# A change to a kernel

A Trainium2 kernel in Tile. Each change is traced through the code before it is run; then its result is given, and at the end why.

## The inputs

From the reference program:

~~~python
D_MODEL = 1024
BATCH = 1
SEQ = 2048
DEPTH = 1
N_Q_HEADS = 8
N_KV_HEADS = 2
HEAD_DIM = 64
WINDOW = 128
ATTN_BLOCK = WINDOW
ROPE_THETA = 10000.0
MLSTM_HEADS = 4
MLSTM_HEAD_DIM = 128
MLSTM_CHUNK = 64
CONV_WIDTH = 4
D_FF = -(-8 * D_MODEL // (3 * 256)) * 256
NORM_EPS = 1e-6
ATTN_Q_WIDTH = N_Q_HEADS * HEAD_DIM
ATTN_KV_WIDTH = N_KV_HEADS * HEAD_DIM
MLSTM_WIDTH = MLSTM_HEADS * MLSTM_HEAD_DIM
IN_SPLIT_SIZES = (ATTN_Q_WIDTH, ATTN_KV_WIDTH, ATTN_KV_WIDTH,
                  MLSTM_WIDTH, MLSTM_WIDTH, MLSTM_WIDTH, MLSTM_WIDTH,
                  MLSTM_HEADS, MLSTM_HEADS, D_MODEL, D_MODEL)
IN_WIDTH = sum(IN_SPLIT_SIZES)
kernel_name = 'hybrid_swa_sink_mlstm_gated_block'
~~~

The reference program's inputs, by name, type and shape:

~~~text
x: float32 [1, 2048, 1024]
c: float32 [1, 1024]
positions: int32 [1, 2048]
w_ada: float32 [1, 1024, 6144]
b_ada: float32 [1, 6144]
g_pre_mix: float32 [1, 1024]
g_post_mix: float32 [1, 1024]
w_in: float32 [1, 1024, 4872]
b_if: float32 [1, 8]
conv_w: float32 [1, 4, 1024]
conv_b: float32 [1, 1024]
attn_sinks: float32 [1, 8]
mlstm_norm_w: float32 [1, 512]
w_branch_attn: float32 [1, 512, 1024]
w_branch_mlstm: float32 [1, 512, 1024]
w_out: float32 [1, 1024, 1024]
g_pre_ffn: float32 [1, 1024]
g_post_ffn: float32 [1, 1024]
w_ffn_gate: float32 [1, 1024, 2816]
w_ffn_up: float32 [1, 1024, 2816]
w_ffn_down: float32 [1, 2816, 1024]
~~~

## The kernel

This version passes the check below. Parts that the changes do not touch are left out, as marked.

~~~python
import math
from contextlib import ExitStack
import numpy as np
import concourse.bass as bass
import concourse.tile as tile
from concourse import mybir
from concourse.masks import make_identity
F32 = mybir.dt.float32
F32R = mybir.dt.float32r
I32 = mybir.dt.int32
U32 = mybir.dt.uint32
AF = mybir.ActivationFunctionType
# ... lines 13 to 15 left out
P = 128
S = 2048
D = 1024
KD = D // P
TB = 512
NT = TB // P
NBLK = S // TB
FF = 2816
NFF = FF // P
T2 = 1024
# ... lines 26 to 28 left out
MH, MD = 4, 128
# ... lines 30 to 40 left out
PI = math.pi
def _parts(value, bits):
    out, rest = [], value
    for b in bits:
        if b is None:
            out.append(float(np.float32(rest)))
            break
        e = math.floor(math.log2(abs(rest))) if rest else 0
        q = 2.0 ** (e - b + 1)
        part = math.floor(rest / q) * q
        out.append(part)
        rest -= part
    return out
def decoder_block(ctx: ExitStack, tc: tile.TileContext, a: dict, out: bass.AP, dbg=None):
    nc = tc.nc
    V, A, G, T = nc.vector, nc.scalar, nc.gpsimd, nc.tensor
    x_d = a["x"][0]
    w_in = a["w_in"][0]
    p1, p1k = ExitStack(), ExitStack()
    const = ctx.enter_context(tc.tile_pool(name="const", bufs=1))
    const.tile([P, 8], F32, name="const_end")
    small = ctx.enter_context(tc.tile_pool(name="small", bufs=2))
    small.tile([P, 8], F32, name="small_end", bufs=1)
    wpool = ctx.enter_context(tc.tile_pool(name="wpool", bufs=2))
    hpool = ctx.enter_context(tc.tile_pool(name="hpool", bufs=1))
# ... lines 66 to 73 stand in the diff
    def nm(s):
        uid[0] += 1
        return f"{s}{uid[0]}"
    def acc_tile():
        return ps_acc.tile([P, 512], F32, tag="acc", name=nm("acc"))
    def mix_tile():
        return ps_mix.tile([P, 512], F32, tag="mix", name=nm("mix"))
    def tx(shape, dtype=F32):
        return tpool.tile(shape, dtype, tag="tx", name=nm("tx"), bufs=6)
    def tm(shape, dtype=F32):
        return mpool.tile(shape, dtype, tag="tm", name=nm("tm"), bufs=9)
    def big(shape, dtype=F32):
        t = bpool.tile([P, 2048], dtype, tag="big", name=nm("big"))
        return t.rearrange("p (k c) -> p k c", k=shape[0])
    w_ada = a["w_ada"][0]
    def load_x(src, big, i):
        xb = big([2, D])
        nc.sync.dma_start(xb, src[i * 256:(i + 1) * 256, :].rearrange("(t p) c -> p t c", p=P))
        return xb
    def load_ada(c0, n):
        kn = 2048 // n
        raws = {0: [], 1: []}
        for k0 in range(0, KD, 4):
            for part in (0, 1):
                if k0 % kn == 0:
                    raws[part].append(big([kn, n]))
# ... lines 100 to 102 left out
    x_first = [load_x(x_d, big, 0)]
# ... lines 104 to 116 left out
    x_first.append(load_x(x_d, big, 1))
# ... lines 118 to 125 left out
    ada_raws = {c0: load_ada(c0, n) for c0, n, _ in ADA[:ADA_AHEAD[0]]}
# ... lines 127 to 137 left out
    V.tensor_scalar(cneg, mt_prev, NEG, None, op0=ALU.mult)
# ... lines 139 to 160 left out
    now = [0.0]
    streams = []
    def mm(o, lhsT, rhs, start, stop, resumed=False):
        n = int(np.prod(rhs.shape[1:]))
        now[0] += max(110.0, n * 0.422) if rhs.dtype == F32R else max(218.0, n * 1.7)
        T.matmul(o, lhsT=lhsT, rhs=rhs, start=start, stop=stop, skip_group_check=resumed)
    def transpose(o, i):
        now[0] += 110.0
# ... lines 169 to 186 stand in the diff
    def finish(sts):
        for st in sts:
            while not st[2]:
                now[0] = max(now[0], min(q[0] for q in streams))
                tick()
    RAWC = KD * 264
    def raw_tile(shape):
        n = int(np.prod(shape))
        t = wpool.tile([P, RAWC], F32, tag="raw", name=nm("raw"))
        return t[:, :n].rearrange("p (k c) -> p k c", k=shape[0])
    def split_tile(name):
        return wpool.tile([P, 1024], F32R, tag="split", name=nm(name), bufs=4)
    def split(src, shape, pair_heads=False, eng=V):
# ... lines 200 to 203 left out
        if pair_heads:
            for k in range(shape[0]):
# ... lines 206 to 208 left out
                eng.tensor_tensor(lk, sv, hk.bitcast(F32), op=ALU.subtract)
        else:
            A.copy(hv, src)
            eng.tensor_tensor(lv, src, hv.bitcast(F32), op=ALU.subtract)
        return hv, lv
    class Raw:
        def __init__(self, load):
            self.load, self.tile, self.left = load, None, 0
    class Piece:
        def __init__(self, raw, view, shape, mms, pair_heads=False):
# ... lines 219 to 221 left out
    def mm3(ps, l, r, first, last):
        mm(ps, l[0], r[0], first, False)
        mm(ps, l[0], r[1], False, False)
        mm(ps, l[1], r[0], False, last)
    def raw_cols(w, nk, c0, n):
        def load():
            t = raw_tile([nk, n])
            nc.sync.dma_start(t, w[:, c0:c0 + n].rearrange("(k p) c -> p k c", p=P))
            return t
        return Raw(load)
    def raw_rows(w, k0, nk, c0):
        def load():
            t = raw_tile([nk, 512])
            nc.sync.dma_start(t, w[k0 * P:(k0 + nk) * P, c0:c0 + 512].rearrange("(k p) c -> p k c", p=P))
            return t
        return Raw(load)
# ... lines 238 to 250 left out
    def token_group(srcs, nk, n, lhs, evac, pair_heads=False, stagger=1):
# ... lines 252 to 254 left out
        def make(si, k0, kc):
            def mms(wt):
                if not acc:
                    acc.extend(acc_tile() for _ in range(NT))
                held.append((wt, k0, kc))
                if len(srcs) - stagger <= si < len(srcs) - 1:
                    return
                for t in range(NT):
                    for w_, k0_, kc_ in held:
                        for j in range(kc_):
                            kk = k0_ + j
                            mm3(acc[t][:, :n], lhs(kk, t), (w_[0][:, j, :], w_[1][:, j, :]), kk == 0, kk == nk - 1)
# ... lines 267 to 271 left out
        for si, (raw, view, k0, kc) in enumerate(srcs):
            yield Piece(raw, view, [kc, n], make(si, k0, kc), pair_heads)
    def srcs_rows(w, nk, c0):
        for k0 in range(0, nk, 4):
            kn = min(4, nk - k0)
# ... lines 277 to 279 left out
    def run(items, between):
        items = list(items)
        pieces = [p for p in items if isinstance(p, Piece)]
        raws = []
        for p in pieces:
            if p.raw not in raws:
                raws.append(p.raw)
        nload = nsplit = 0
        done = 0
        def advance():
            nonlocal nload, nsplit
            while True:
                alive = sum(1 for r in raws[max(0, nload - 3):nload] if r.left)
                if nload < len(raws) and alive < 2:
                    between.get(nload, lambda: None)()
                    raws[nload].tile = raws[nload].load()
                    nload += 1
                    continue
                if nsplit < len(pieces) and nsplit < done + 2 and pieces[nsplit].raw.tile is not None:
# ... lines 299 to 305 left out
        for it in items:
            if not isinstance(it, Piece):
                it()
                continue
            for _ in it.mms(it.wt):
                tick()
            tick()
# ... lines 313 to 320 left out
    gg_m = mpool.tile([P, D], F32, name="gg_m")
    gg_f_d = tc.dram_tile([P, D], F32, name="gg_f_d")
    def ada_tail(acc, part, ch, kind):
        c0 = part * D + ch * 256
        ps = mix_tile()
        if kind in ("scale", "shift"):
            for j in range(2):
                mm(ps[:, j:j + 1], acc[:, j * P:(j + 1) * P], ones[:, 0:1], True, True)
            for j in range(2):
                t = ch * 2 + j
                if kind == "scale":
                    dst, g = (s1, "g_pre_mix") if part == 1 else (s2, "g_pre_ffn")
                    V.scalar_tensor_tensor(dst[:, t:t + 1], ps[:, j:j + 1], b1[:, part * 8 + t:part * 8 + t + 1],
                                           col(g, t), op0=ALU.add, op1=ALU.mult)
                else:
                    dst = sh1 if part == 0 else sh2
                    V.tensor_tensor(dst[:, t:t + 1], ps[:, j:j + 1], col("b_ada", part * 8 + t), op=ALU.add)
        else:
            g = "g_post_mix" if part == 2 else "g_post_ffn"
            gb = tx([P, 256])
            nc.sync.dma_start(gb, a[g][:, ch * 256:(ch + 1) * 256].to_broadcast([P, 256]))
            mm(ps[:, :256], ones, acc, True, True)
            if part == 2:
                V.tensor_tensor(gg_m[:, ch * 256:(ch + 1) * 256], ps[:, :256], gb, op=ALU.mult)
# ... lines 345 to 354 left out
    def ada_first(c0, n, raws, on_pe):
        t0, nt = c0 // P, n // P
        acc = [tm([P, n]) for _ in range(2)]
        pt = mix_tile()
# ... lines 359 to 367 left out
        for part in (0, 1):
            r = 1 if part in on_pe else P
            for j in range(nt):
                mm(pt[:, part * 8 + j:part * 8 + j + 1], acc[part][:r, j * P:(j + 1) * P], ones[:r, 0:1], True, True)
        V.tensor_tensor(sh1[:, t0:t0 + nt], pt[:, :nt], col("b_ada", t0, nt), op=ALU.add)
        V.tensor_tensor(s1[:, t0:t0 + nt], pt[:, 8:8 + nt], b1[:, 8 + t0:8 + t0 + nt], op=ALU.add)
        V.tensor_tensor(s1[:, t0:t0 + nt], s1[:, t0:t0 + nt], col("g_pre_mix", t0, nt), op=ALU.mult)
    def ada_stream(parts, gap):
        for part, kind in parts:
            for ch in range(4):
                c0 = part * D + ch * 256
                acc = small.tile([P, 256], F32, tag="acc_ada", name=nm("acc_ada"), bufs=1)
                for k0 in range(0, KD, 2):
                    raw = tx([P, 2, 256])
                    nc.sync.dma_start(raw, w_ada[:, c0:c0 + 256].rearrange("(p k) c -> p k c", k=KD)[:, k0:k0 + 2, :])
                    ada_terms(acc, raw, k0, 2)
                    yield gap
                if kind == "gate":
                    br = tx([1, 256])
                    nc.sync.dma_start(br, a["b_ada"][:, c0:c0 + 256])
                    V.tensor_tensor(acc[0:1, :], acc[0:1, :], br, op=ALU.add)
                    yield gap
                ada_tail(acc, part, ch, kind)
                yield gap
    def rsqrt_of_sumsq(ss, n, r=None):
        ms = small.tile([P, 4], F32, tag="ms", name=nm("ms"), bufs=4)
        V.tensor_scalar(ms[:, :n], ss, 1.0 / D, EPS, op0=ALU.mult, op1=ALU.add)
        if r is None:
            r = small.tile([P, 4], F32, tag="rs", name=nm("rs"), bufs=6)
# ... lines 397 to 399 left out
    def hprep(key, src, big, s_c, sh_c, first=False):
# ... lines 401 to 404 left out
        xbs = x_first if first else [load_x(src, big, i) for i in range(2)]
        for i in range(2):
            xb = xbs[i]
            ss = small.tile([P, 4], F32, tag="ss", name=nm("ss"), bufs=4)
            for t in range(2):
                for hf in range(2):
                    junk = tx([P, 512])
                    A.activation(junk, xb[:, t, hf * 512:(hf + 1) * 512], AF.Square, accum_out=ss[:, 2 * hf + t:2 * hf + t + 1])
            V.tensor_tensor(ss[:, 0:2], ss[:, 0:2], ss[:, 2:4], op=ALU.add)
            r = rsqrt_of_sumsq(ss[:, 0:2], 2)
            for t in range(2):
# ... lines 416 to 419 left out
                xs.append(xb[:, t, :])
        yield L_X
        for k in range(KD):
            ps = mix_tile()
            for t in range(NT):
                transpose(ps[:, t * P:(t + 1) * P], xs[t][:, k * P:(k + 1) * P])
            A.activation(hi[:, k, :], ps, AF.Identity, scale=s_c[:, k:k + 1], bias=sh_c[:, k:k + 1])
            v = tx([P, 512])
            A.activation(v, ps, AF.Identity, scale=s_c[:, k:k + 1], bias=sh_c[:, k:k + 1])
# ... lines 429 to 435 stand in the diff
                st["ss"] = small.tile([P, 8], F32, tag="ss8", name=nm("ss8"), bufs=2)
                st["keep"] = keep([NT, 512])
# ... lines 438 to 447 stand in the diff
            sx = small.tile([P, 2], F32, tag="sx", name=nm("sx"), bufs=4)
# ... lines 449 to 454 stand in the diff
                else:
# ... lines 456 to 461 stand in the diff
        for hf in range(2):
# ... lines 463 to 469 stand in the diff
    x1 = [tc.dram_tile([TB, D], F32, name=f"x1_{b}") for b in range(NBLK)]
    def rope_tables(b):
        def t_():
            return tx([P, NT, 32])
        y, t1, t2, fr = t_(), t_(), t_(), t_()
        V.tensor_tensor(y, inv_freq.unsqueeze(1).to_broadcast([P, NT, 32]),
                        pos[:, b * NT:(b + 1) * NT].unsqueeze(2).to_broadcast([P, NT, 32]), op=ALU.mult)
        MAG = 1.5 * 2.0 ** 23
        def rnd(dst, src, step, scale=None):
            if scale is None:
                V.tensor_scalar(dst, src, MAG * step, None, op0=ALU.add)
            else:
                V.tensor_scalar(dst, src, scale, MAG * step, op0=ALU.mult, op1=ALU.add)
            V.tensor_scalar(dst, dst, -MAG * step, None, op0=ALU.add)
        first = True
        for e in (20, 8):
            rnd(t1, y, 2.0 ** e)
            V.tensor_tensor(y, y, t1, op=ALU.subtract)
# ... lines 488 to 493 left out
            rnd(t2, t1, 1.0, scale=fa * sc)
            V.scalar_tensor_tensor(t2, t1, fa * sc, t2, op0=ALU.mult, op1=ALU.subtract)
            if first:
                V.tensor_copy(fr, t2)
            else:
                V.tensor_tensor(fr, fr, t2, op=ALU.add)
            V.scalar_tensor_tensor(fr, t1, fb * sc, fr, op0=ALU.mult, op1=ALU.add)
            V.scalar_tensor_tensor(fr, t1, fc * sc, fr, op0=ALU.mult, op1=ALU.add)
            first = False
        rnd(t1, fr, 1.0)
        V.tensor_tensor(fr, fr, t1, op=ALU.subtract)
        p1, p2, p3 = _parts(2.0 * PI, (12, 12, None))
        def reduce_(z):
            rnd(t1, z, 1.0, scale=1.0 / (2.0 * PI))
            for p_ in (p1, p2, p3):
                V.scalar_tensor_tensor(z, t1, -p_, z, op0=ALU.mult, op1=ALU.add)
# ... lines 510 to 514 left out
        V.scalar_tensor_tensor(t2, y, -1.0, y, op0=ALU.mult, op1=ALU.min)
        sin = small.tile([P, NT, 32], F32, tag="sin", name=nm("sin"), bufs=1)
        cos = small.tile([P, NT, 32], F32, tag="cos", name=nm("cos"), bufs=1)
        A.activation(sin, y, AF.Sin)
        A.activation(cos, t2, AF.Sin, bias=half_pi[:, 0:1])
# ... lines 520 to 522 left out
    vat = kvp.tile([P, NT + 1, P], F32, name="vat")
    vmt = kvp.tile([P, NT, MH, MD + 1], F32, name="vmt")
    for t in range(NT):
# ... lines 526 to 528 left out
    gt = kvp.tile([P, NT, 36], F32, name="gt")
# ... lines 530 to 536 left out
    def c_tile(n):
        C[n] = kvp.tile([P, MH, MD + 1], F32, tag="cst", name=nm("cst"), bufs=3)
        return C[n]
    hp0 = hprep(0, x_d[0:TB, :], big, s1, sh1, first=True)
    next(hp0)
    tables = {}
    def first_h(c0, n, on_pe):
        ada_first(c0, n, ada_raws[c0], on_pe)
        for _ in range(n // P):
            next(hp0)
    w_ba = a["w_branch_attn"][0]
    w_bm = a["w_branch_mlstm"][0]
    def block(b):
        R = {}
        def lhs_h(kk, t):
            return tuple(p_[:, kk, t * P:(t + 1) * P] for p_ in H[b])
        def rhs_h(kk):
            return tuple(p_[:, kk, :] for p_ in H[b])
        def big_of(key, dtype=F32):
            if key not in R:
                R[key] = big([4, TB], dtype)
            return R[key]
        def rope(ps, heads, t):
# ... lines 560 to 573 left out
            V.tensor_tensor(yy[:, :, 0, :], yy[:, :, 0, :], zz[:, :, 0, :], op=ALU.subtract)
            (G if heads == HKV else V).tensor_tensor(yy[:, :, 1, :], yy[:, :, 1, :], zz[:, :, 1, :], op=ALU.add)
            return y
        def q_stream(t, y):
            yield L_ROPE
            qth, qtl = big_of("qth", F32R), big_of("qtl", F32R)
            pt = mix_tile()
            for j in range(GQ):
                transpose(pt[:, j * P:(j + 1) * P], y[:, j * P:(j + 1) * P])
            pv = pt.rearrange("p (j t) -> p j t", j=GQ)
            hi = qth[:, :, t * P:(t + 1) * P]
            A.activation(hi, pv, AF.Copy, scale=HD ** -0.5)
            V.scalar_tensor_tensor(qtl[:, :, t * P:(t + 1) * P], pv, HD ** -0.5, hi.bitcast(F32), op0=ALU.mult, op1=ALU.subtract)
        R["qk"] = []
        def evac_q(t, ps):
            R["qk"].append(spawn(q_stream(t, rope(ps, HQ, t))))
        yield from token_group(srcs_rows(w_in, KD, C_Q), KD, 512, lhs_h, evac_q, pair_heads=True)
        def carry():
            if b > 0:
                V.tensor_copy(kth[:, :P], kth[:, TB:TB + P].bitcast(F32))
# ... lines 594 to 599 stand in the diff
            nc.sync.dma_start(raw[:, :, 256:], w_in[:, C_IF:C_IF + 8].rearrange("(k p) c -> p k c", p=P))
            return raw
        def k_stream(t, y):
            yield L_ROPEK
            pt = mix_tile()
            transpose(pt[:, :P], y)
            hi = kth[:, (t + 1) * P:(t + 2) * P]
            A.copy(hi, pt[:, :P])
            V.tensor_tensor(ktl[:, (t + 1) * P:(t + 2) * P], pt[:, :P], hi.bitcast(F32), op=ALU.subtract)
        def evac_kv(t, ps):
# ... lines 610 to 612 left out
            R["qk"].append(spawn(k_stream(t, rope(ps, HKV, t))))
        raw_kv = Raw(load_kv)
        yield from token_group([(raw_kv, (lambda r, j=j: r[:, j:j + 2, :]), j, 2) for j in range(0, KD, 2)], KD, 264, lhs_h, evac_kv)
        def gates():
            fv = gt[:, :, 32:36]
            e_, u_, d_, l_, n_ = [small.tile([P, NT, 4], F32, tag=f"sp{i}", name=nm("sp"), bufs=1) for i in range(5)]
# ... lines 619 to 623 left out
            V.tensor_tensor(d_, e_, d_, op=ALU.subtract)
            V.reciprocal(n_, u_)
            V.tensor_tensor(d_, d_, n_, op=ALU.mult)
            V.tensor_tensor(l_, l_, d_, op=ALU.add)
            V.scalar_tensor_tensor(fv, fv, 0.0, l_, op0=ALU.min, op1=ALU.subtract)
            yield L_GATE
            pg = mix_tile()
            for t in range(NT):
# ... lines 632 to 637 left out
            for t in range(NT):
# ... lines 639 to 643 left out
            V.tensor_tensor(rw[0:4, :], ig, bc_, op=ALU.subtract)
            V.tensor_tensor(rw[32:36, :], bc_, mrow[:, 1:], op=ALU.subtract)
            V.tensor_scalar(rw[64:68, :], mrow[:, 1:], -1.0, None, op0=ALU.mult)
            sm = small.tile([MH, 8], F32, tag="sm", name=nm("sm"), bufs=1)
# ... lines 648 to 653 left out
            mp = small.tile([P, MH, 8], F32, tag="mp", name=nm("mp"), bufs=1)
# ... lines 655 to 657 left out
            for t in range(NT):
                transpose(pc_[:, t * 68:(t + 1) * 68], rw[:, t * P:(t + 1) * P])
            cl = small.tile([P, NT, 3, 4], F32, tag="cl", name=nm("cl"), bufs=1)
            pv_ = pc_[:, :NT * 68].rearrange("p (t w) -> p t w", t=NT)
            for i in range(3):
                V.tensor_copy(cl[:, :, i, :], pv_[:, :, 32 * i:32 * i + 4])
            ex = small.tile([P, 3, NT, MH], F32, tag="ex", name=nm("ex"), bufs=1)
# ... lines 665 to 670 left out
        def attention(t):
# ... lines 672 to 681 left out
            banks = {}
            sc = {g: tm([P, GQ, P]) for g in range(2)}
            for jj in range(2):
                for g in range(2):
                    banks[g, jj] = mix_tile()
                for u in range(2):
                    j = 2 * jj + u
                    for lt, rt, st_, sp_ in ((qth, kth, True, False), (qth, ktl, False, False), (qtl, kth, False, True)):
                        for g in range(2):
                            pr = slice(g * 64, (g + 1) * 64)
                            mm(banks[g, jj][:, u * 256 + k0:u * 256 + 256], lt[pr, j, qs], rt[pr, ks], st_, sp_)
                for g in range(2):
                    bv = banks[g, jj].rearrange("p (u k) -> p u k", u=2)
                    dst = sc[g][:, 2 * jj:2 * jj + 2, :]
                    A.copy(dst, bv[:, :, P:])
                    mk = m_prev.bitcast(U32).unsqueeze(1).to_broadcast([P, 2, P])
                    V.copy_predicated(dst, mk, negc.unsqueeze(1).to_broadcast([P, 2, P]) if first else bv[:, :, :P])
# ... lines 699 to 705 left out
            V.tensor_tensor(es, sinks, mx, op=ALU.subtract)
# ... lines 707 to 717 left out
            for g in range(2):
                pt = mix_tile()
                for j in range(GQ):
                    transpose(pt[:, j * P:(j + 1) * P], sc[g][:, j, :])
                pc = tm([P, GQ, P])
                ptv = pt.rearrange("p (j q) -> p j q", j=GQ)
                V.tensor_tensor(pc, ptv, mt_cur.unsqueeze(1).to_broadcast([P, GQ, P]), op=ALU.mult)
                pcs.append(pc)
                if not first:
                    pp = tm([P, GQ, P])
                    V.tensor_tensor(pp, ptv, mt_prev.unsqueeze(1).to_broadcast([P, GQ, P]), op=ALU.mult)
                    pps.append(pp)
                yield L_PT if g == 0 else L_PV
            yps = mix_tile()
            for src_, tt, st_, sp_ in ((pcs, t + 1, True, first), (pps, t, False, True)):
                for g, p_ in enumerate(src_):
                    mm(yps[g * 64:(g + 1) * 64, :], vat[:, tt, g * 64:(g + 1) * 64], p_.rearrange("p j q -> p (j q)"), st_, sp_)
            now[0] -= 1500.0
            yv = yps.rearrange("p (j q) -> p j q", j=GQ)
            A.copy(yah[:, :, qs], yv)
            V.tensor_tensor(yal[:, :, qs], yv, yah[:, :, qs].bitcast(F32), op=ALU.subtract)
# ... lines 739 to 742 left out
        def stage2():
            finish(R["qk"])
            R["att"] = [spawn(attention_pair((0, 2)), L_QK), spawn(attention_pair((1, 3)), L_QK + L_ATT2)]
            R["gs"] = [spawn(gates(), L_QK)]
            if b == 0:
                R["ada_m"] = [spawn(ada_stream([(2, "gate")], 5000.0))]
# ... lines 749 to 755 left out
        def evac_qk(i, ps):
# ... lines 757 to 766 left out
            dst = big_of("qm" if i < 4 else "km")[:, i % 4, :]
# ... lines 768 to 775 left out
        def chunk_state(c):
# ... lines 777 to 779 left out
            n_ = b * NT + c
            Cnew = c_tile(n_ + 1)
# ... lines 782 to 793 left out
            if n_ > 0:
# ... lines 795 to 800 left out
            pcn = [mix_tile() for _ in range(2)]
            for hh in range(MH):
                mm(pcn[hh // 2][:, (hh % 2) * 129:(hh % 2) * 129 + 129], kw[:, hh, :], vmt[:, c, hh, :], True, True)
            for hh in range(MH):
                o = pcn[hh // 2][:, (hh % 2) * 129:(hh % 2) * 129 + 129]
                if n_ == 0:
                    V.tensor_copy(Cnew[:, hh, :], o)
                else:
                    V.scalar_tensor_tensor(Cnew[:, hh, :], C[n_][:, hh, :], ex[:, 2, c, hh:hh + 1], o, op0=ALU.mult, op1=ALU.add)
        def chunk_out(c):
# ... lines 811 to 814 left out
            n_ = b * NT + c
# ... lines 816 to 822 left out
            st = small.tile([P, MH, 6], F32, tag="st", name=nm("st"))
            mv = small.tile([P, MH, 2], F32, tag="mv", name=nm("mv"))
            vr = small.tile([P, MH], F32, tag="vr", name=nm("vr"))
            pn = [mix_tile() for _ in range(2)]
            for hh in range(MH):
                o = pn[hh // 2][:, (hh % 2) * 129:(hh % 2) * 129 + 129]
                if n_ > 0:
                    mm(o, qs_[:, hh, :], C[n_][:, hh, :], True, False)
                mm(o, wd[:, hh, :], vmt[:, c, hh, :], n_ == 0, True)
            for hh in range(MH):
                V.bn_stats(st[:, hh, :], pn[hh // 2][:, (hh % 2) * 129:(hh % 2) * 129 + P])
            for h2 in range(2):
                V.tensor_copy(den[:, 2 * h2:2 * h2 + 2], pn[h2][:, :258].rearrange("p (u w) -> p u w", u=2)[:, :, P])
            for hh in range(MH):
                V.bn_aggr(mv[:, hh, :], st[:, hh, :])
# ... lines 838 to 847 left out
            for hh in range(MH):
                o = pn[hh // 2][:, (hh % 2) * 129:(hh % 2) * 129 + P]
                V.tensor_scalar(ym[:, hh, :], o, mv[:, hh, 0:1], cf[:, hh:hh + 1], op0=ALU.subtract, op1=ALU.mult)
# ... lines 851 to 857 left out
            V.tensor_tensor(yml[:, :, cs], yt, ymh[:, :, cs].bitcast(F32), op=ALU.subtract)
        def mlstm():
            outs = []
            for c in range(NT):
                yield from chunk_state(c)
                outs.append(spawn(chunk_out(c), L_OUT))
                yield L_STATE
            R["outs"] = outs
        def stage4():
            for i in range(2):
                A.activation(R["ga", i], R["ga", i], AF.Sigmoid)
            R["ml"] = [spawn(mlstm(), L_ML)]
        yield stage4
        def branch_tiles(w, perm, rhs, evac):
            for i0 in range(0, KD, 4):
                def load(i0=i0):
                    raw = raw_tile([4, 512])
                    if perm:
                        for g in range(2):
                            nc.sync.dma_start(raw[g * 64:(g + 1) * 64],
                                              w[g * 256:(g + 1) * 256, i0 * P:i0 * P + 512].rearrange("(j d) c -> d j c", d=64))
                    else:
                        nc.sync.dma_start(raw, w[:, i0 * P:i0 * P + 512].rearrange("(k p) c -> p k c", p=P))
                    return raw
                raw = Raw(load)
                for i2 in range(0, 4, 2):
                    def mms(wt, i=i0 + i2):
                        hi, lo = rhs()
                        for j in range(2):
                            ps = acc_tile()
                            for kk in range(4):
                                mm3(ps, tuple(p_[:, kk, j * P:(j + 1) * P] for p_ in wt), (hi[:, kk, :], lo[:, kk, :]), kk == 0, kk == 3)
# ... lines 890 to 899 left out
        def stage5():
            finish(R["ml"])
            finish(R["outs"])
            if b + 1 == NBLK:
                finish(R_ada[1:])
                finish([F["hc"]])
                open_hc()
                for n_, i_ in (("11", 0), ("11", 1), ("21", 0), ("21", 1), ("T2", 0), ("T2", 1), ("T4", 0)):
                    fetch(n_, i_)
# ... lines 909 to 911 left out
        def evac_m(i, ps):
# ... lines 913 to 916 left out
            A.copy(hi, g_)
            G.tensor_tensor(lo, g_, hi.bitcast(F32), op=ALU.subtract)
        yield from branch_tiles(w_bm, False, lambda: (R["ymh"], R["yml"]), evac_m)
        def stage6():
            if b == 0:
                finish(R["ada_m"])
                R_ada.append(spawn(ada_stream([(4, "scale"), (3, "shift")], 9000.0)))
# ... lines 924 to 939 stand in the diff
        yield last[-1]
        if b + 1 < NBLK:
            yield lambda: finish([R["hp"]])
    R_ada = []
    PROD = (("11", "11"), ("12", "21"), ("S2", "T2"), ("22", "T4"), ("S1", "T1"), ("S3", "T3"), ("S4", "22"))
    IN_X = (0, 2, 4, 6)
# ... lines 946 to 952 stand in the diff
        return F["pool"].tile([P, TB], F32, tag="w", name=nm("w"), bufs=16)
    def quad(t):
        return t.rearrange("p (k c) -> p k c", k=4)
    def split_unit(src, hi=None, lo=None):
        if hi is None:
            t = split_tile("hl")
            hi, lo = t[:, :TB], t[:, TB:]
        v = (lambda t: quad(t)) if len(src.shape) == 3 else (lambda t: t)
        A.copy(v(hi), src)
        V.tensor_tensor(v(lo), src, v(hi).bitcast(F32), op=ALU.subtract)
        return hi, lo
# ... lines 964 to 969 stand in the diff
        parts = [p for p in items if isinstance(p, Part)]
        raws = []
        for p in parts:
            if p.raw not in raws:
                raws.append(p.raw)
        nload = nprep = done = 0
        made = {}
        def advance(most=len(parts)):
            nonlocal nload, nprep
            while True:
                alive = sum(1 for r in raws[max(0, nload - 3):nload] if r.left)
                if nload < len(raws) and alive < 2:
                    raws[nload].tile = raws[nload].load()
                    nload += 1
                    continue
                if nprep < most and nprep < done + parts[nprep].ahead and parts[nprep].raw.tile is not None:
                    p = parts[nprep]
                    made[nprep] = p.prep()
                    p.raw.left -= 1
                    nprep += 1
                    continue
                return
        yield advance
        for it in items:
            if not isinstance(it, Part):
# ... lines 995 to 1003 stand in the diff
    def open_hc():
        p1k.close()
        hcp = ctx.enter_context(tc.tile_pool(name="hcp", bufs=1, side="right", reuse_waits="tile"))
        for name, tag in (("11", "hhi"), ("21", "hlo")):
            t = hpool.tile([P, KD, TB], F32R, tag=tag, name=f"hc{name}")
            HC[name] = t[:, :4, :], t[:, 4:, :]
        t2h, t2l, t4h = [hcp.tile([P, 4, TB], F32R, name=f"hc{x}") for x in ("T2h", "T2l", "T4h")]
        hcp.tile([P, 8], F32, name="hc_end")
        HC["T2"] = t2h, t2l
        HC["T4"] = [t4h, None]
        HC["T1"], HC["T3"], HC["22"] = [None, None], [None, None], [None, None]
    def hc_part(name, i):
        if HC[name][i] is None:
            HC[name][i] = big([4, TB], F32R)
        return HC[name][i]
    hc_d = tc.dram_tile([P, len(NAMES), 2, 4, TB], F32, name="hc_d")
    def ob():
        return opool.tile([P, TB], F32, tag="ob", name=nm("ob"), bufs=5)
    def fetch(name, i):
        nc.sync.dma_start(hc_part(name, i).bitcast(F32), hc_d[:, NAMES.index(name), i])
    STAGED, PLACED = True, False
    def h_combine(b2, staged, gap):
        def put(name, k, v):
            if staged:
                t = opool.tile([P, 2, TB], F32R, tag="os", name=nm("os"), bufs=1)
                split_unit(v, t[:, 0, :], t[:, 1, :])
# ... lines 1030 to 1035 stand in the diff
            x_ = t.rearrange("p (t c) -> p t c", t=4)
            nc.sync.dma_start(x_, x1[b2 * 2 + i][:, c0:c0 + P].rearrange("(t p) c -> p t c", p=P))
            return x_
        def scaled(x_, i):
            t0 = b2 * 8 + i * 4
            V.tensor_tensor(x_, x_, rx[:, t0:t0 + 4].unsqueeze(2).to_broadcast([P, 4, P]), op=ALU.mult)
        def turned(x_, k, half):
            kk = k + 4 * half
            ps = mix_tile()
            for t in range(4):
                transpose(ps[:, t * P:(t + 1) * P], x_[:, t, :])
# ... lines 1047 to 1091 stand in the diff
        def q(kh, nh):
            return raw.tile[:, kh * 4:kh * 4 + 4, nh * P:(nh + 1) * P]
        def make(name):
            def prep():
                if name == "11":
                    src = q(0, 0)
                elif name == "12":
                    src = q(1, 0)
                elif name == "22":
                    src = q(1, 1)
                else:
                    if name == "S2":
                        st["S1"], st["S2"] = quad(unit()), quad(unit())
                        V.tensor_tensor(st["S1"], q(0, 1), q(1, 1), op=ALU.add)
                        V.tensor_tensor(st["S2"], st["S1"], q(0, 0), op=ALU.subtract)
                        t = st["S2"]
                    elif name == "S1":
                        t = st["S1"]
                    else:
                        t = q(0, 1) if name == "S3" else q(1, 0)
                        V.tensor_tensor(t, *((q(0, 0), t) if name == "S3" else (t, st["S2"])), op=ALU.subtract)
# ... lines 1113 to 1115 left out
        return [make(x) for x, _ in PROD]
    def pair_parts(w, p, done):
        raw = raw_cols2(w, p)
        R = {}
        def make(i, prep):
            B = PROD[i][1]
            def mms(wt):
# ... lines 1123 to 1129 left out
                for kk in range(4):
                    l, r = (hi[:, kk, :], lo[:, kk, :]), tuple(t[:, kk, :] for t in HC[B])
# ... lines 1132 to 1135 left out
                combine(i, ps, R, unit, done)
            pt = Part(raw, prep, mms)
            pt.ahead = 4
            return pt
        for i, prep in enumerate(a_operands(raw)):
# ... lines 1141 to 1161 left out
        else:
            done("12", ps, True)
    def raw_cols2(w, p):
        def load():
            t = raw_tile([KD, 256])
            nc.sync.dma_start(t, w[:, p * 256:(p + 1) * 256].rearrange("(k p) c -> p k c", p=P))
            return t
        return Raw(load)
# ... lines 1170 to 1183 stand in the diff
    def gate_up(b2):
        late = None
        for p in range(NP):
            g = {}
            def done_g(qd, t, in_psum, g=g):
                g[qd] = unit()
                A.activation(g[qd], t, AF.Sigmoid)
                V.tensor_tensor(g[qd], t, g[qd], op=ALU.mult)
            def done_u(qd, t, in_psum, p=p, g=g):
                V.tensor_tensor(g[qd], t, g[qd], op=ALU.mult)
                names = {"11": "11", "12": "21", "21": "12", "22": "22"}
                F["a", names[qd]] = g[qd]
                if qd != "12":
                    nc.sync.dma_start(as_d[b2][:, IDX[names[qd]], p, :], g[qd])
                    return
                g["all"] = {n: F.pop(("a", n)) for n in ("11", "12", "21", "22")}
            def a_sums(p=p, g=g):
                a_ = g["all"]
                s1_, s2_, s4_ = unit(), unit(), unit()
                V.tensor_tensor(s1_, a_["21"], a_["22"], op=ALU.add)
                V.tensor_tensor(a_["21"], a_["11"], a_["21"], op=ALU.subtract)
                V.tensor_tensor(s2_, s1_, a_["11"], op=ALU.subtract)
                V.tensor_tensor(s4_, a_["12"], s2_, op=ALU.subtract)
# ... lines 1207 to 1212 stand in the diff
                yield late
            yield from gp[2:4]
            if b2 == 0:
                yield load
            yield from gp[4:] + up[:3]
            if b2 == 0:
                yield sums
            yield from up[3:]
            late = a_sums
        yield late
    IDX = {x: i for i, (x, _) in enumerate(PROD)}
    def down(b2):
        last = b2 + 1 == NB2
        R = [dict() for _ in range(NT)]
        Y = {}
        def load_ab(i, p0, n):
            def load():
                t = raw_tile([4, TB])
                nc.sync.dma_start(t[:, 0:n, :], as_d[b2][:, i, p0:p0 + n, :])
                bn = PROD[i][1]
                if bn[0] == "T":
                    nc.sync.dma_start(t[:, 2:2 + n, :], ws_d[:, int(bn[1]) - 1, p0:p0 + n, :])
                else:
                    kh, nh = int(bn[0]) - 1, int(bn[1]) - 1
                    nc.sync.dma_start(t[:, 2:2 + n, :], wdn[p0 * 256:(p0 + n) * 256, nh * TB:(nh + 1) * TB]
                                      .rearrange("(k h p) c -> h p k c", h=2, p=P)[kh])
                return t
            return Raw(load)
        ss = {}
        def done(t):
            def go(qd, y, in_psum):
                row, half = int(qd[0]) - 1, int(qd[1]) - 1
                tok = row * NT + t
                if tok not in ss:
                    ss[tok] = small.tile([P, 2], F32, tag="ss2", name=nm("ss2"), bufs=8)
                junk = unit()
                A.activation(junk, y, AF.Square, accum_out=ss[tok][:, half:half + 1])
                o = junk if in_psum else y
                V.tensor_tensor(o, y, F["gg"][:, half * TB:(half + 1) * TB], op=ALU.mult)
                Y[tok, half] = o
                if (tok, 1 - half) not in Y:
                    return
                s = small.tile([P, 1], F32, tag="ss1", name=nm("ss1"), bufs=4)
                V.tensor_tensor(s, ss[tok][:, 0:1], ss[tok][:, 1:2], op=ALU.add)
                r = rsqrt_of_sumsq(s, 1)
                blk, r0 = b2 * 2 + row, t * P
                for h2 in range(2):
                    c = slice(h2 * TB, (h2 + 1) * TB)
                    xr = unit()
                    nc.sync.dma_start(xr, x1[blk][r0:r0 + P, c])
                    V.scalar_tensor_tensor(xr, Y.pop((tok, h2)), r[:, 0:1], xr, op0=ALU.mult, op1=ALU.add)
                    nc.sync.dma_start(out[b2 * T2 + row * TB + r0:b2 * T2 + row * TB + r0 + P, c], xr)
            return go
        def make(raw, i, p, j):
            def prep():
                return split_unit(raw.tile[:, j, :]) + split_unit(raw.tile[:, 2 + j, :])
            def mms(ab):
                ah, al, bh, bl = ab
                if p == 0:
                    for t in range(NT):
# ... lines 1273 to 1276 left out
                for t in range(NT):
                    ps = R[t]["X" if i in IN_X else "Y"]
                    c = slice(t * P, (t + 1) * P)
                    mm(ps, ah[:, c], bh, p == 0 and i in (0, 1, 3, 5), False, True)
                    mm(ps, ah[:, c], bl, False, False, True)
                    mm(ps, al[:, c], bh, False, p == NP - 1, True)
                    yield
                    if p == NP - 1:
                        combine(i, ps, R[t], unit, done(t))
            pt = Part(raw, prep, mms, weave=i in IN_X)
            pt.ahead = 2
# ... lines 1288 to 1294 stand in the diff
                n = min(2, NP - p0)
# ... lines 1296 to 1308 stand in the diff
                yield lambda: tables.update({0: rope_tables(0)})
            yield lambda ch=ch: first_h(*ch)
        for b in range(NBLK):
            yield from block(b)
    def program2():
        yield rest_of_hc
        for b2 in range(NB2):
            yield from gate_up(b2)
            yield from down(b2)
    second = run2(program2())
    F["ahead"] = next(second)
    run(program(), {i: lambda i=i: ada_raws.update({c0: load_ada(c0, n) for c0, n, _ in ADA[ADA_AHEAD[i - 1]:ADA_AHEAD[i]]}) for i in (1, 2)})
    open_ffn()
    for _ in second:
        pass
_INS = ["x", "c", "positions", "w_ada", "b_ada", "g_pre_mix", "g_post_mix", "w_in", "b_if", "conv_w", "conv_b",
        "attn_sinks", "mlstm_norm_w", "w_branch_attn", "w_branch_mlstm", "w_out", "g_pre_ffn", "g_post_ffn",
# ... lines 1326 to 1342 left out
~~~

## The check

Each version is built for the chip and then run in the instruction-level simulator with its race detector on. The run must end, and the outputs must be finite and agree with the reference within bounds. A version can fail by a data race, a semaphore race, a deadlock, NaN or inf, wrong values, a read of memory that it has not written, or a refusal by the build. The simulator fills memory that was never written with NaN and refuses most reads of bytes that still belong to an earlier tile. Tile gives a tile its slot at its first write; tiles of one tag take their slots in the order in which the code first writes them, while other ready work may be reordered; a deadlock over slots is found when the kernel is built. The race detector takes semaphore waits and drains, with what follows from them, as order. Queue order serves between TensorE's matmuls and transposes, except in the row-tile case below; on another engine it does not order a compute instruction's write after an earlier compute instruction's read, whatever the distance. It also counts as data races, when nothing orders them, two engines on one PSUM bank and 32-partition quadrant, reads included; two matmuls from different row tiles of one tiling mode into one bank and quadrant; and two Pool instructions in which different Q7 cores both read or both write the same 16 partitions, the cores being counted from each operand's start partition. A wait on an engine's compute instruction covers its earlier compute instructions. Most reads of SBUF or PSUM bytes last written under another tensor's name are refused, padding included.

## Change 1, to the kernel above

~~~diff
--- before.py
+++ after.py
@@ -66,8 +66,8 @@
     bpool = ctx.enter_context(tc.tile_pool(name="bpool", bufs=9))
     ps_acc = ctx.enter_context(tc.tile_pool(name="ps_acc", bufs=4, space=PSUM))
     ps_mix = ctx.enter_context(tc.tile_pool(name="ps_mix", bufs=4, space=PSUM))
+    mpool = p1.enter_context(tc.tile_pool(name="mpool", bufs=1))
     tpool = p1.enter_context(tc.tile_pool(name="tpool", bufs=1))
-    mpool = p1.enter_context(tc.tile_pool(name="mpool", bufs=1))
     opool = ctx.enter_context(tc.tile_pool(name="opool", bufs=1, side="right"))
     kvp = p1k.enter_context(tc.tile_pool(name="kvp", bufs=1, side="right"))
     uid = [0]
@@ -169,18 +169,20 @@
         k = i.shape[0]
         T.transpose(o, i, ident[:k, :k])
     def spawn(gen, delay=0.0):
-        st = [now[0] + delay, gen, False]
+        st = [now[0] + delay, gen, False, False]
         streams.append(st)
         return st
     def step(st):
         try:
-            st[0] = now[0] + next(st[1])
+            r = next(st[1])
+            r, st[3] = r if isinstance(r, tuple) else (r, False)
+            st[0] = now[0] + r
         except StopIteration:
             st[2] = True
             streams.remove(st)
-    def tick():
+    def tick(banks=True):
         while True:
-            due = [st for st in streams if st[0] <= now[0]]
+            due = [st for st in streams if st[0] <= now[0] and (banks or not st[3])]
             if not due:
                 return
             step(min(due, key=lambda st: st[0]))
@@ -429,7 +431,7 @@
             (G if first else V).tensor_tensor(lo[:, k, :], v, hi[:, k, :].bitcast(F32), op=ALU.subtract)
             yield L_HT
     rx = const.tile([P, S // P], F32, name="rx")
-    def residual_out(nk, lhs, w, keep, resid, gg, dst, t0):
+    def residual_out(nk, lhs, w, keep, resid, gg, dst, t0, late=None):
         st = {}
         def evac(hf, t, ps):
             if not st:
@@ -438,10 +440,20 @@
             ss = st["ss"]
             junk = tx([P, 512])
             A.activation(junk, ps, AF.Square, accum_out=ss[:, hf * 4 + t:hf * 4 + t + 1])
-            y = st["keep"][:, t, :] if hf == 0 else tx([P, 512])
+            if late is not None and hf and not t:
+                st["keep2"] = keep([NT, 512])
+            y = st["keep"][:, t, :] if hf == 0 else tx([P, 512]) if late is None else st["keep2"][:, t, :]
             V.tensor_tensor(y, ps, gg[:, hf * 512:(hf + 1) * 512], op=ALU.mult)
             if hf == 0:
                 return
+            rest = norm_and_add(t, y)
+            if late is None:
+                for _ in rest:
+                    pass
+            else:
+                late.append(rest)
+        def norm_and_add(t, y):
+            ss = st["ss"]
             s = small.tile([P, 1], F32, tag="ss1", name=nm("ss1"), bufs=4)
             V.tensor_tensor(s, ss[:, t:t + 1], ss[:, 4 + t:5 + t], op=ALU.add)
             r = rsqrt_of_sumsq(s, 1)
@@ -449,6 +461,7 @@
             for h2 in range(2):
                 c = slice(h2 * 512, (h2 + 1) * 512)
                 xr = resid(t, c)
+                yield 4000.0
                 y0 = y if h2 else st["keep"][:, t, :]
                 if h2:
                     V.scalar_tensor_tensor(xr, y0, r[:, 0:1], xr, op0=ALU.mult, op1=ALU.add)
@@ -456,6 +469,7 @@
                     A.activation(y0, y0, AF.Copy, scale=r[:, 0:1])
                     G.tensor_tensor(xr, y0, xr, op=ALU.add)
                 nc.sync.dma_start(dst[t * P:(t + 1) * P, c], xr)
+                yield 2000.0
                 A.activation(y0, xr, AF.Square, accum_out=sx[:, h2:h2 + 1])
             V.tensor_tensor(sx[:, 0:1], sx[:, 0:1], sx[:, 1:2], op=ALU.add)
             rsqrt_of_sumsq(sx[:, 0:1], 1, rx[:, t0 + t:t0 + t + 1])
@@ -463,7 +477,7 @@
             yield from token_group(srcs_rows(w, nk, hf * 512), nk, 512, lhs, lambda t, ps, hf=hf: evac(hf, t, ps))
     def load_rows(src):
         def rows(t, c):
-            xr = tx([P, 512])
+            xr = unit() if "pool" in F else tx([P, 512])
             nc.sync.dma_start(xr, src[t * P:(t + 1) * P, c])
             return xr
         return rows
@@ -594,6 +608,8 @@
                 V.tensor_copy(ktl[:, :P], ktl[:, TB:TB + P].bitcast(F32))
                 V.tensor_copy(vat[:, 0, :], vat[:, NT, :])
         yield carry
+        if b == 2:
+            yield lambda: F.update(hc=spawn(h_combine(0, STAGED, 8500.0)))
         def load_kv():
             raw = raw_tile([KD, 264])
             nc.sync.dma_start(raw[:, :, :256], w_in[:, C_K:C_K + 256].rearrange("(k p) c -> p k c", p=P))
@@ -924,16 +940,15 @@
             if b == 1:
                 finish(R_ada)
                 R_ada.append(spawn(ada_stream([(5, "gate")], 12000.0)))
-                R["hc"] = spawn(h_combine(0, STAGED, 9500.0), 20000.0)
-                F["hc"] = R["hc"]
             if b + 1 < NBLK:
                 R["hp"] = spawn(hprep(b + 1, x_d[(b + 1) * TB:(b + 2) * TB, :], big, s1, sh1))
                 tables[b + 1] = rope_tables(b + 1)
         yield stage6
         if b + 1 == NBLK:
-            yield lambda: [fetch(n_, i_) for n_, i_ in (("T4", 1), ("T1", 0), ("T1", 1), ("T3", 0))]
+            yield lambda: [fetch(n_, i_) for n_, i_ in (("T4", 1), ("T1", 0), ("T1", 1))]
         last = list(residual_out(KD, lambda kk, t: tuple(R[m, kk // 4][:, kk % 4, t * P:(t + 1) * P] for m in ("mh", "ml")),
-                                 a["w_out"][0], big, load_rows(x_d[b * TB:(b + 1) * TB, :]), gg_m, x1[b], b * NT))
+                                 a["w_out"][0], big, load_rows(x_d[b * TB:(b + 1) * TB, :]), gg_m, x1[b], b * NT,
+                                 F["rest"] if b + 1 == NBLK else None))
         yield from last[:-1]
         if b + 1 == NBLK:
             yield lambda: F["ahead"](2)
@@ -946,7 +961,7 @@
     wg, wu, wdn = a["w_ffn_gate"][0], a["w_ffn_up"][0], a["w_ffn_down"][0]
     NB2 = S // T2
     HC = {}
-    F = {}
+    F = {"rest": []}
     as_d = [tc.dram_tile([P, 7, NP, TB], F32, name=f"as_d{i}") for i in range(NB2)]
     ws_d = tc.dram_tile([P, 4, NP, TB], F32, name="ws_d")
     def unit():
@@ -964,6 +979,7 @@
     class Part:
         def __init__(self, raw, prep, mms, weave=False):
             self.raw, self.prep, self.mms, self.weave = raw, prep, mms, weave
+            self.before = lambda: None
             raw.left += 1
     def run2(items):
         items = list(items)
@@ -995,9 +1011,9 @@
                 it()
                 continue
             advance()
+            it.before()
             for _ in it.mms(made.pop(done)):
-                if it.weave:
-                    tick()
+                tick(it.weave)
             done += 1
             advance()
     NAMES = ("11", "21", "T2", "T4", "T1", "T3", "22")
@@ -1030,6 +1046,7 @@
                 nc.sync.dma_start(hc_d[:, NAMES.index(name), :, k, :], t.bitcast(F32))
             else:
                 split_unit(v, hc_part(name, 0)[:, k, :], hc_part(name, 1)[:, k, :])
+                F["put"].add((name, k))
         def load(k, half, i):
             t = ob()
             c0 = (k + 4 * half) * P
@@ -1047,45 +1064,44 @@
             q = ob()
             A.activation(q, ps, AF.Identity, scale=s2[:, kk:kk + 1], bias=sh2[:, kk:kk + 1])
             return q
+        QUADS = ((0, 0), (0, 1), (1, 0), (1, 1))
+        order = [(k, half, i) for k in range(4) for half, i in QUADS]
+        x_ = load(*order[0])
+        yield gap
         for k in range(4):
             q = {}
-            for half, i, name in ((0, 0, "11"), (0, 1, "12")):
-                x_ = load(k, half, i)
-                yield gap
+            for half, i in QUADS:
                 scaled(x_, i)
-                yield gap
-                q[name] = turned(x_, k, half)
-                yield gap
+                yield gap, True
+                q[f"{half + 1}{i + 1}"] = turned(x_, k, half)
+                if (half, i) != (1, 1):
+                    x_ = load(*order[order.index((k, half, i)) + 1])
+                    yield gap
+            t1 = ob()
+            V.tensor_tensor(t1, q["12"], q["11"], op=ALU.subtract)
+            yield gap
+            put("11", k, q.pop("11"))
+            V.tensor_tensor(q["12"], q["22"], q["12"], op=ALU.subtract)
+            yield gap
             t2 = ob()
-            V.tensor_tensor(t2, q["12"], q["11"], op=ALU.subtract)
-            put("11", k, q.pop("11"))
+            V.tensor_tensor(t2, q["22"], t1, op=ALU.subtract)
+            put("21", k, q["21"])
             yield gap
-            put("T1", k, t2)
-            x_ = load(k, 1, 1)
+            V.tensor_tensor(q["21"], q["21"], t2, op=ALU.subtract)
+            put("T2", k, t2)
             yield gap
-            scaled(x_, 1)
+            put("T4", k, q.pop("21"))
+            if k < 3:
+                x_ = load(k + 1, 0, 0)
             yield gap
-            q["22"] = turned(x_, k, 1)
+            put("T1", k, t1)
             yield gap
-            V.tensor_tensor(t2, q["22"], t2, op=ALU.subtract)
-            V.tensor_tensor(q["12"], q["22"], q["12"], op=ALU.subtract)
             put("T3", k, q.pop("12"))
             yield gap
             put("22", k, q.pop("22"))
-            x_ = load(k, 1, 0)
-            yield gap
-            scaled(x_, 0)
-            put("T2", k, t2)
-            yield gap
-            q21 = turned(x_, k, 1)
-            yield gap
-            put("21", k, q21)
-            V.tensor_tensor(t2, q21, t2, op=ALU.subtract)
-            yield gap
-            put("T4", k, t2)
             yield gap
     def rest_of_hc():
-        for n_, i_ in (("T3", 1), ("22", 0), ("22", 1)):
+        for n_, i_ in (("T3", 0), ("T3", 1), ("22", 0), ("22", 1)):
             fetch(n_, i_)
     def a_operands(raw):
         st = {}
@@ -1170,14 +1186,14 @@
     def down_weights(p):
         st = {}
         def load():
+            if not p:
+                finish(F["rest"])
             st["raw"] = big([2, D])
-            nc.sync.dma_start(st["raw"], wdn[p * 256:(p + 1) * 256, :].rearrange("(k p) c -> p k c", p=P))
+            tc.keep_in_program_order(nc.sync.dma_start(st["raw"], wdn[p * 256:(p + 1) * 256, :].rearrange("(k p) c -> p k c", p=P)))
         def sums():
             q = {f"{k + 1}{h + 1}": st["raw"][:, k, h * TB:(h + 1) * TB] for k in range(2) for h in range(2)}
-            V.tensor_tensor(q["11"], q["12"], q["11"], op=ALU.subtract)
-            V.tensor_tensor(q["12"], q["22"], q["12"], op=ALU.subtract)
-            V.tensor_tensor(q["22"], q["22"], q["11"], op=ALU.subtract)
-            V.tensor_tensor(q["21"], q["21"], q["22"], op=ALU.subtract)
+            for o, x, y in (("11", "12", "11"), ("12", "22", "12"), ("22", "22", "11"), ("21", "21", "22")):
+                tc.keep_in_program_order(V.tensor_tensor(q[o], q[x], q[y], op=ALU.subtract))
             for i, n in enumerate(("11", "22", "12", "21")):
                 nc.sync.dma_start(ws_d[:, i, p, :], q[n])
         return load, sums
@@ -1207,6 +1223,9 @@
                 for n, t_ in (("S1", s1_), ("S3", a_["21"]), ("S2", s2_), ("S4", s4_)):
                     nc.sync.dma_start(as_d[b2][:, IDX[n], p, :], t_)
             gp, up = list(pair_parts(wg, p, done_g)), list(pair_parts(wu, p, done_u))
+            if b2 and p == 0:
+                for i, pt in enumerate(gp):
+                    pt.before = lambda i=i: placed(PROD[i][1])
             load, sums = down_weights(p)
             yield from gp[:2]
             if late:
@@ -1288,7 +1307,8 @@
             return pt
         if not last:
             def next_h():
-                F["hp"] = spawn(h_combine(b2 + 1, PLACED, 3800.0), 4000.0)
+                F["put"] = set()
+                F["hp"] = spawn(h_combine(b2 + 1, PLACED, 3000.0))
             yield next_h
         for i in range(7):
             for p0 in range(0, NP, 2):
@@ -1296,13 +1316,18 @@
                 raw = load_ab(i, p0, n)
                 for j in range(n):
                     yield make(raw, i, p0 + j, j)
-        if not last:
-            yield lambda: finish([F["hp"]])
+    def placed(name):
+        st = F["hp"]
+        while (name, 3) not in F["put"]:
+            now[0] = max(now[0], st[0])
+            step(st)
     def open_ffn():
         p1.close()
         F["pool"] = ctx.enter_context(tc.tile_pool(name="fpool", bufs=1, reuse_waits="tile"))
+        unit()
         F["gg"] = F["pool"].tile([P, D], F32, name="gg_f")
         nc.sync.dma_start(F["gg"], gg_f_d)
+        F["rest"] = [spawn(r, 1000.0 + i * 4000.0) for i, r in enumerate(F["rest"])]
     def program():
         for i, ch in enumerate(ADA):
             if i == 3:
~~~

### Trace

1. Hunks in order.
 - `mpool` is entered before `tpool`, both in `p1`.
 - `spawn`/`step`/`tick`: a fourth field marks a stream whose next step needs PSUM banks; `tick(False)` skips it.
 - `residual_out`: `late`, a second big tile `keep2`, and the tail becomes the generator `norm_and_add`.
 - `load_rows`: `unit()` once `"pool" in F`.
 - `h_combine(0, STAGED, 8500.0)` is spawned in block 2 after `carry`, not in block 1's `stage6`.
 - Fetch of `("T3", 0)` moves to `rest_of_hc`.
 - `Part.before`, `F["put"]`, `placed`; the `finish([F["hp"]])` ending `down` goes.
 - `h_combine` body reordered over tags `ob` (5), `os` (1) and `mix` (4).
 - `down_weights`: `finish(F["rest"])`, `keep_in_program_order`.
 - `open_ffn`: a discarded `unit()` ahead of `gg_f`, and the rests spawned.

2. Pool order. Does anything touch `mpool` or `tpool` after `p1.close()`? The late tails are unstarted generators until `open_ffn` spawns them, and by then `"pool" in F`, so their `xr` is a `unit()`. `gg_m` is read only by the `V.tensor_tensor(y, ps, gg...)` in `evac`, which is before the close. `fpool` still holds 16 tiles of 2 KiB plus 4 KiB; only the order inside it changes. The discarded `unit()` is never written, so it takes no slot.

3. Tuple protocol. `yield gap, True` yields a tuple; `r, st[3] = r if isinstance(r, tuple) else (r, False)` handles it and plain floats alike. `spawn` builds four fields, so `st[3]` exists before the first step.

4. Big tiles in block 3, nine slots. Before the change, around `residual_out`: T4 low, T1 high, T1 low, T3 high, `mh` two, `ml` two, `keep`: nine. Now T3 high is replaced by `keep2`, first written at `hf == 1, t == 0`, while `mh`/`ml` are still read by later matmuls: again nine. Then `rest_of_hc` fetches four (T3 both, 22 both), which need the four slots of `mh`/`ml`; their last readers are matmuls traced earlier. That makes seven HC tiles plus `keep` and `keep2`: nine. Who frees a slot for `st["raw"] = big([2, D])` at p = 0? `finish(F["rest"])` stands just before it, so every access to `keep` and `keep2` is traced earlier than the raw's first write. Later raws rotate through two slots. The slot cycle is closed by that line.

5. Small tags in the tails. Four tails interleave, first steps at 1000, 5000, 9000, 13000.
 - `rs` has 6 slots: four `r` live.
 - `sx` has 4 slots: four live, none requested elsewhere at that time.
 - `ss1` and `ms` are written and consumed inside one step.
 - `w` units: at most four `xr` at once, of 16. Before `load`, only gate products 0 to 3 run and `late` is None; S1 and S2 are the printed extra units there, the combine lines being left out. Counted from the printed lines, no shortage appears.

6. Tail data. Per `h2`: `xr` loaded, then yield, then `xr` combined with `y0`, stored to `x1[3]`, then yield, then Square into `y0`. For `h2 == 0` `y0` is `keep`, for `h2 == 1` it is `keep2[:, t, :]`; both were written by `evac` for every t. `keep2` is created only at t = 0 and indexed afterwards. With `late is None`, `for _ in rest: pass` runs the tail at once, as formerly. Readers of `x1[3]` and `rx[:, 12:16]` are `h_combine(1)` and `down`'s `done`, both traced after `load` of p = 0 has finished all tails.

7. Staged `h_combine(0)`. Needs `x1[0]`, `x1[1]`, `rx` columns 0 to 7, `s2`, `sh2`. Its spawn is an item of block 2 after the Q group; block 1's last piece was run before. `s2` and `sh2` come from the stream that block 1's `stage6` finishes. `F["hc"]` is set before block 3's `finish([F["hc"]])`, and all `hc_d` writes precede the fetches.

8. `ob` slots, five. k = 0:
 - x; q11 (x freed after the transposes); x; q12; x; q21; x; q22. At q22's write: q11, q12, q21, x, q22: five.
 - x is freed, `t1` enters: q11, q12, q21, q22, t1: five. `put("11")` frees q11, then `t2`: five.
 - `t2` ends at `put("T2")`, q21 at `put("T4")`, so the next load makes four: q12, q22, t1, x.
 A middle trip (k = 1) begins with x alone once 22 is put; k = 3 loads nothing further. Each request follows the needed release in trace order.

9. Values. T1 = 12−11, T3 = 22−12 in place, T2 = 22−T1, T4 = 21−T2. The old body computed the same four. `put("21")` is traced before q21 is overwritten; Tile orders that reuse. The name `f"{half + 1}{i + 1}"` gives 12 for (0,1) and 21 for (1,0), as before.

10. PSUM in `down(0)`. X sums in four banks across i = 0, 2, 4, 6, and Y occupies four at i = 1, 3, 5. Could `turned` ask for a `mix` bank while Y holds it? `turned` is reached only after `yield gap, True`, and `tick(it.weave)` passes False for Y parts. Its bank is filled and evacuated within one step. In gate parts `tick` also gets False.

11. Placing for b2 = 1. `placed("11")` runs before gate part 0 and steps until `("11", 3)` is put, which comes after all four `turned` of k = 3; so all bank steps end before gate_up(1) allocates any PSUM. Put order at k = 3 is 11, 21, T2, T4, T1, T3, 22, which equals `PROD[i][1]` for i = 0 to 6. Every name is therefore written for k = 0 to 3 before its matmuls are traced. Preparation ahead touches only weight operands. HC overwrites follow gate_up(0)'s reads, and `down` reads no HC. The up parts follow all of `gp`. If the stream has already ended, `F["put"]` holds every name and the loop is not entered.

12. `finish` calls `tick()` with banks allowed: at p = 0's load the only live streams are the tails, which use no PSUM.

13. `run2` turns `program2` into a list at priming. `before` lambdas bind `i` by default and look up `F` at call time, so the missing `F["hp"]` then does no harm.

14. `keep_in_program_order` wraps a load and four subtractions. The four tuples reproduce the old order and operands. Everything they wait for is traced earlier (steps 4 and 6), so trace order on those queues makes no cycle. The builder's own code for it is not visible.

15. Engine legality: new operands are SBUF on Vector and Scalar, with PSUM read as the one `ps` input. GpSimd sees `xr` and `y0`, in SBUF.

16. Weighing: no fault was followed to a failure. The riskiest new access is the p = 0 weight load into a freed big slot, closed by `finish(F["rest"])`; next is the HC placement during gate_up(1), closed by `pt.before`. The forecast is a pass, with some doubt left for the omitted combine lines.

Verdict before the run: it passes the check (chance of passing: 85 in 100).

### Result

The version passed the check. It also gave the right result on a Trainium2 chip.

## Why change 1 passed

A near version produced NaN or inf:

~~~text
NonfiniteError: x1_1_192 has 65536 nan elements, 100%
~~~

From that version to this one:

~~~diff
--- before.py
+++ after.py
@@ -609,4 +609,6 @@
                 V.tensor_copy(vat[:, 0, :], vat[:, NT, :])
         yield carry
+        if b == 2:
+            yield lambda: F.update(hc=spawn(h_combine(0, STAGED, 8500.0)))
         def load_kv():
             raw = raw_tile([KD, 264])
@@ -939,6 +941,4 @@
                 finish(R_ada)
                 R_ada.append(spawn(ada_stream([(5, "gate")], 12000.0)))
-                R["hc"] = spawn(h_combine(0, STAGED, 8500.0), 20000.0)
-                F["hc"] = R["hc"]
             if b + 1 < NBLK:
                 R["hp"] = spawn(hprep(b + 1, x_d[(b + 1) * TB:(b + 2) * TB, :], big, s1, sh1))
~~~

`h_combine(0, ...)` loads from `x1[b2 * 2 + i]`, so from `x1[0]` and `x1[1]`. In unrolled code like this, with no Sync `add_manual_dep`, Tile makes a load wait only for writes already traced, a rule that comes from the code's trace order and the message. `x1[1]` is written by block 1's `residual_out`, which follows `yield stage6`.

The new order prefetches: the first `turned` is followed in the same step by `load(*order[...])` for `i = 1`. The near version spawned the stream in block 1's `stage6` with delay 20000. The `x1[1]` load was therefore due two gaps after the start, at 20000 + 2 × 8500 = 37000. By the kernel's own clock, block 1's output product alone takes 192 matmuls × 216 ns, about 41500. The old order, with three gaps of 9500, came due at 48500.

The message fits: `x1_1_192` had 65536 NaN elements, 100%, and one `load` reads 4 × 128 rows by 128 columns = 65536. It is likely that load.

In the passing version `if b == 2: yield lambda: F.update(hc=spawn(...))` stands after `carry` in block 2. All of block 1's pieces and evacuations are traced by then, whatever the delays. The chip run was right; the near version on the chip is not run.

The trace in hindsight. The forecast was right. Step 7 decided it: the spawn is an item of block 2 and "block 1's last piece was run before", which is the order the near version lacked. Step 16 ranked the p = 0 weight load as riskiest and did not name the spawn, though step 7 had closed it. The pass settles the doubts of steps 5 and 14 for the check: the `w` units suffice, and `keep_in_program_order` made no cycle. Step 5 rested in part on combine lines left out, step 14 on builder code not visible.

To carry over. When a delayed stream is reordered or prefetches earlier, compare the trace position of each DRAM read with that of its writer. A spawn placed after the items that trace the writes orders the two; a delay in estimated time does so only while the load comes due after the writer.
